# A change to a kernel

A Trainium2 kernel in raw Bass. Each change is traced through the code before it is run; then its result is given, and at the end why.

## The inputs

From the reference program:

~~~python
D_MODEL = 2048
BATCH = 1
SEQ = 512
DEPTH = 1
D_MIX = D_MODEL
POOL_WIDTH = D_MIX // 2
SSM_WIDTH = D_MIX - POOL_WIDTH
POOL_WINDOWS = (2, 4, 8, 16)
N_POOL_GROUPS = len(POOL_WINDOWS)
POOL_GROUP = POOL_WIDTH // N_POOL_GROUPS
SSM_GROUP = 16
N_SSM_GROUPS = SSM_WIDTH // SSM_GROUP
SSM_STATE = 64
PLE_DIM = 256
EPS = 1e-6
DT_MIN = 1e-3
DT_MAX = 1e-1
A_RE_MAX = -1e-4
HEAD_DIM = 128
N_HEADS_TOTAL = D_MODEL // HEAD_DIM
N_HEADS_A = N_HEADS_TOTAL // 2
N_HEADS_B = N_HEADS_TOTAL - N_HEADS_A
DIFF_QK_DIM = HEAD_DIM // 2
WIDTH_A = N_HEADS_A * HEAD_DIM
WIDTH_B = N_HEADS_B * HEAD_DIM
MIX_WIDTH = WIDTH_A + WIDTH_B
IN_PROJ_WIDTH = 3 * WIDTH_A + 3 * WIDTH_B
DILATED_PATTERNS = ((128, 1), (512, 4), (2048, 16))
D_FF = -(-8 * D_MODEL // (3 * 256)) * 256
ROPE_THETA = 10000.0
RMS_EPS = 1e-6
Q_BLOCK = 128
_drawn_inputs = setup_inputs
def setup_inputs(seed=0):
    out = dict(first_inputs(seed))
    for name, value in second_inputs(seed + 1).items():
        if name != "x":
            out[name + "_2"] = value
    return out
def setup_inputs(seed=0):
    import zlib
    import numpy as np
    out = dict(_drawn_inputs(seed))
    spreads = {}
    factors = {'norm_gain': 5.49,
     'pool_scale': 8.0,
     'a_re': 64.0,
     'a_im': 41.984,
     'log_dt': 42.064,
     'b_re': 59.024,
     'b_im': 59.128,
     'c_re': 59.432,
     'c_im': 58.4,
     'final_gain': 2.741,
     'g_pre_attn_2': 3.83,
     'g_out_a_2': 22.126,
     'lambda_k1_2': 4.821,
     'lambda_q2_2': 64.0,
     'lambda_k2_2': 64.0,
     'g_subln_b_2': 24.564,
     'g_post_attn_2': 10.019,
     'g_pre_ffn_2': 2.985,
     'g_post_ffn_2': 11.849,
     'w_ple_gate': 2.99}
    for name, (base, spread) in spreads.items():
        noise = np.random.default_rng([zlib.crc32(name.encode()), seed]).standard_normal(out[name].shape)
        drawn = base * np.exp(spread * noise) if base else spread * noise
        out[name] = __import__('jax').numpy.asarray(drawn.astype(out[name].dtype))
    for name, factor in factors.items():
        out[name] = (out[name] * factor).astype(out[name].dtype)
    return out
~~~

## The kernel

This version passes the check below. Parts that the changes do not touch are left out, as marked.

~~~python
import concourse.bass as bass
from concourse import mybir
from contextlib import ExitStack
import numpy as np
FP32 = mybir.dt.float32
FP32R = mybir.dt.float32r
I32 = mybir.dt.int32
ALU = mybir.AluOpType
ACT = mybir.ActivationFunctionType
AX = mybir.AxisListType
P = 128
S = 512
D = 2048
DT = D // P
TILES = 16
EPS = 1e-6
N_HEADS = 16
# ... lines 18 to 25 left out
U_PG = U_PLE + 2
U_QKV = U_PG + DT
U_OUT2 = U_QKV + 3 * N_HEADS
U_FFN = U_OUT2 + DT
# ... lines 30 to 34 left out
O_PG = O_PLE + DT
O_QKV = O_PG + DT
O_OUT2 = O_QKV + 3 * N_HEADS
O_FFN = O_OUT2 + DT
FFN_OUTS = 2 * FF_CHUNK + DT
READ0 = 4
# ... lines 41 to 46 left out
X_PG = X_PLE + 2
X_QKV = X_PG + DT
X_OUT2 = X_QKV + DT
X_FFN = X_OUT2 + DT
X_HID = X_FFN + DT
ADA_W = 1024
ADA_SLOTS = 4
ADA_PARTS = [(0, 52, 0), (0, 52, 1), (52, 80, 0), (52, 80, 1), (80, 96, 0), (80, 96, 1)]
ADA_CHUNKS = [(k, t, h) for k, (t0, t1, h) in enumerate(ADA_PARTS) for t in range(t0, t1)]
ADA_FIRST = [ADA_CHUNKS.index((k, t0, h)) for k, (t0, t1, h) in enumerate(ADA_PARTS)]
# ... lines 57 to 63 stand in the diff
V_GOA = V_DS + MIX_TILES
V_GSB = V_GOA + 1
V_BADA = V_GSB + 1
V_W = V_BADA + 6 * DT
C_ID, C_ONE = 0, P
# ... lines 69 to 85 left out
BLK = [0, P, 3 * P, 6 * P]
# ... lines 87 to 93 left out
def build(nc, w_units, w_ada, c_row, x_t, p_t, vec_d, con_d, mask_d, ssm_par, ssm_bc, w_pool_d,
# ... lines 95 to 98 left out
    K = 1024
# ... lines 100 to 103 left out
    XH = at("XH", X0, [P, DT, S], FP32R)
    XL = at("XL", X0 + 32 * K, [P, DT, S], FP32R)
# ... lines 106 to 113 left out
    CON = at("CON", T0, [P, C_W])
# ... lines 115 to 127 left out
    IDENT = CON[:, C_ID:C_ID + P]
# ... lines 129 to 176 left out
    QR = at("QR", B0, [P, S])
    KR = at("KR", B0 + 2 * K, [P, S])
    VT = at("VT", B0 + 4 * K, [P, S])
    VS = at("VS", B0 + 6 * K, [P, 4, P])
# ... lines 181 to 193 left out
    with ExitStack() as ctx:
        PS = ctx.enter_context(nc.psum_tensor("PS", [P, 8, S], FP32))
# ... lines 196 to 198 left out
        hi_ready, lo_ready, out_done, out_read = (sem(n) for n in ("hi_ready", "lo_ready", "out_done", "out_read"))
# ... lines 200 to 223 left out
        rope_ready, vt_ready, vtr_done, vs_ready, qk_done = (
            sem(n) for n in ("rope_ready", "vt_ready", "vtr_done", "vs_ready", "qk_done"))
        nm_ready, p_ready, pw_ready, tp_done, pt_ready, pv_done, mix_ready = (
            sem(n) for n in ("nm_ready", "p_ready", "pw_ready", "tp_done", "pt_ready", "pv_done", "mix_ready"))
        ot_ready, ot_squared, ot_normed, ot_rooted, ot_scaled, mt_done = (
            sem(n) for n in ("ot_ready", "ot_squared", "ot_normed", "ot_rooted", "ot_scaled", "mt_done"))
# ... lines 230 to 281 left out
        def _(gp):
# ... lines 283 to 302 left out
            for n in range(N_IN):
                gp.wait_ge(out_read, READ0 + n + 1)
# ... lines 305 to 323 left out
            gp.wait_ge(out_done, N_IN)
# ... lines 325 to 330 left out
            gp.wait_ge(nm_ready, N_HEADS)
# ... lines 332 to 349 left out
        def act_attention(act, prep_hi, ada_row):
            def exps(h, kind):
                act.wait_ge(nm_ready, h + 1)
                maps = 1 if kind == "A" else 2
                scale = P ** -0.5 if kind == "A" else 64 ** -0.5
                for m in range(maps):
                    for b in range(4):
                        w = (b + 1) * P
                        blk = SMX[:, m, BLK[b]:BLK[b] + w]
                        col = 4 * m + b
                        kw = {} if kind == "A" else {"accum_out": SML[:, 16 + col:17 + col]}
                        ins = act.activation(blk, blk, ACT.Exp, bias=SML[:, 8 + col:9 + col],
                                             scale=scale, **kw)
                ins.then_inc(p_ready, 1)
            def pt_copies(h, prev):
                if prev:
                    act.wait_ge(pv_done, h)
                for b in range(4):
                    act.wait_ge(tp_done, 4 * h + b + 1)
                    w = (b + 1) * P
                    act.activation(PT[:, BLK[b]:BLK[b] + w], PS[:, TURN_BANK[b], 0:w], ACT.Copy)\
                       .then_inc(pt_ready, 1)
            def outputs_squared(h):
                act.wait_ge(ot_ready, h + 1)
                for b in range(4):
                    ins = act.activation(OSQ[:, b, :], OT[:, b, :], ACT.Square, accum_out=SML[:, 32 + b:33 + b])
                ins.then_inc(ot_squared, 1)
            def outputs_rooted(h):
                act.wait_ge(ot_normed, h + 1)
                act.activation(SML[:, 36:40], SML[:, 36:40], ACT.Sqrt).then_inc(ot_rooted, 1)
            def mixed(h, kind):
                act.wait_ge(mt_done, h + 1)
                gain = VEC[:, V_GOA:V_GOA + 1] if kind == "A" else SM1[:, 21:22]
                act.activation(row(BB, h), PS[:, 4, :], ACT.Copy, scale=gain).then_inc(mix_ready, 1)
# ... lines 384 to 396 stand in the diff
                    u = 3 * c + k
                    if prev or k:
                        prep_hi(half + (u + 1) // 2, (u + 1) % 2)
                    if not prev and k == 1:
                        act.wait_ge(row_ready, 2)
                        act.activation(R1ROW[:, :], PS[:, 6, :], ACT.Copy).then_inc(row_copied, 1)
                    if k == 0 and turned:
                        outputs_rooted(h - 2)
                    if k == 0 and prev:
                        exps(h - 1, prev)
                    if k == 2 and prev:
                        pt_copies(h - 1, turned)
# ... lines 409 to 422 stand in the diff
            step(0, 1, "A", None)
            with act.Fori(1, 4) as i:
                step(i, 0, "A", "A")
                step(i, 1, "A", "A")
            step(4, 0, "A", "A")
            step(4, 1, "B", "A")
# ... lines 429 to 448 stand in the diff
        def _(act):
            def prep_hi(half, slot):
                act.wait_ge(raw_loaded[slot], 16 * (half + 1))
                act.activation(WH[:, slot, :], RAW[:, slot, :], ACT.Copy).then_inc(hi_ready, 1)
            def input_hi(n):
                if n >= 2:
                    act.wait_ge(out_done, n - 1)
                prep_hi(n // 2, n % 2)
# ... lines 457 to 479 left out
            def kernel_copies(t):
                if t >= 1:
                    act.wait_ge(tz_loaded, 16 * CQ * t)
                for h in range(2):
                    act.wait_ge(k_done, 2 * t + h + 1)
                    ins = act.activation(KS[0:16, 4 * h:4 * h + 4, :],
                                         PS[0:16, 2 + h, :].rearrange("p (g n) -> p g n", g=4), ACT.Copy)
# ... lines 487 to 507 left out
            def state_copy(t):
# ... lines 509 to 511 left out
                act.activation(SL[:, :], PS[:, 6, :], ACT.Copy).then_inc(s_copied, 1)
# ... lines 513 to 538 left out
            for n in range(4, N_IN):
# ... lines 540 to 562 left out
                if n == 31:
# ... lines 564 to 566 left out
                    for t in range(8):
                        act.activation(GH[:, t, :], PROJ[:, t, :], ACT.Copy).then_inc(xh_ready, 1)
# ... lines 569 to 571 left out
            def ada_silu(k):
                act.wait_ge(cb_loaded, 16 * (k + 1))
                act.activation(CB[:, :], CB[:, :], ACT.Silu).then_inc(cb_ready, 1)
            def glu_sigmoid(j):
                act.wait_ge(out_done, O_GLU + 2 * j + 2)
                act.wait_ge(sig_used, j + 1)
                act.activation(SIG[:, j % 2, :], PS[:, 2 * (j % 2) + 1, :], ACT.Sigmoid).then_inc(sig_ready, 1)
            def scan_hi(tiles):
                for t in tiles:
                    act.wait_ge(sig_used, 2 + t + 1)
                    act.activation(XH[:, 8 + t, :], PROJ[:, t, :], ACT.Copy).then_inc(xh_ready, 1)
            for j in range(8):
                if j >= 2:
                    glu_sigmoid(j - 1)
                act.wait_ge(out_done, O_GLU + 2 * j)
# ... lines 587 to 594 left out
                if 2 <= j <= 5:
                    for t in range(2 * j - 4, 2 * j - 2):
                        act.wait_ge(mixed_read, t + 1)
                        act.activation(XH[:, t, :], PGATE[:, t, :], ACT.Copy).then_inc(xh_ready, 1)
# ... lines 599 to 606 left out
            act.wait_ge(out_done, O_OUT)
# ... lines 608 to 618 left out
            for n in range(DT):
# ... lines 620 to 627 left out
                if n == DT - 1:
                    act.wait_ge(ple_loaded, 16)
                    act.wait_ge(ends_freed, 1)
                    for t in range(2):
                        act.activation(XH[:, t, :], SIG[:, t, :], ACT.Copy).then_inc(xh_ready, 1)
                act.wait_ge(out_done, O_OUT + n + 1)
            ada_row(1)
            def gate_hi(tiles):
                for t in tiles:
                    act.wait_ge(out_read, READ0 + O_OUT + t + 1)
                    act.activation(XH[:, t, :], RES[:, t, :], ACT.Copy).then_inc(xh_ready, 1)
            for s in range(2):
                prep_hi(U_PLE // 2 + (s + 1) // 2, (s + 1) % 2)
                gate_hi(range(2 + 7 * s, 9 + 7 * s))
                if s == 1:
                    ada_silu(1)
                act.wait_ge(out_done, O_PLE + 8 * (s + 1))
# ... lines 645 to 648 left out
            for n in range(DT):
                prep_hi((U_PG + n + 1) // 2, (n + 1) % 2)
                if n >= 1:
                    gate_square(n - 1)
                act.wait_ge(out_done, O_PG + n + 1)
# ... lines 654 to 657 left out
            prep_hi(U_QKV // 2, 1)
            token_scales(act, 2, first=True)
            act.dma_start(x2_d, RES[:, :, :]).then_inc(saved, 16)
            act.wait_ge(ada_used, ADA_FIRST[2])
            act.dma_start(MASK[:, :, :], mask_d).then_inc(rope_loaded, 16)
            act.wait_ge(rope_saved, 16)
# ... lines 664 to 672 stand in the diff
                if n == 7:
                    ada_row(3)
                    ada_silu(3)
                if n == DT - 1:
                    act.activation(SPARE, ONES[:, 0:1], ACT.Sqrt)
                act.wait_ge(out_done, O_OUT2 + n + 1)
                act.activation(RES[:, n, :], PS[:, n % 2, :], ACT.Copy, scale=GATE[:, n:n + 1])
                if n >= 2:
                    act.wait_ge(acc_done, DT - 1 + n - 1)
                act.activation(SIG[:, n % 2, :], PS[:, n % 2, :], ACT.Square).then_inc(out_read, 1)
            prep_hi(U_FFN // 2, 1)
# ... lines 684 to 692 left out
            ada_silu(4)
            def ffn(c, first=False, last=False):
                u, o = U_FFN // 2 + FFN_UNITS // 2 * c, O_FFN + FFN_OUTS * c
                for k in range(FFN_UNITS):
                    if not (first and k == 0) and not (last and k == FFN_UNITS - 1):
                        prep_hi(u + (k + 1) // 2, (k + 1) % 2)
                    if last and k == 3:
                        ada_row(5)
                        ada_silu(5)
                    if k < 2 * FF_CHUNK:
                        act.wait_ge(out_done, o + k + 1)
# ... lines 704 to 707 left out
                    elif not last:
                        act.wait_ge(out_done, o + 2 * FF_CHUNK + 4 * (k - 2 * FF_CHUNK + 1))
                    else:
# ... lines 711 to 715 left out
                        for t in range(4 * q, 4 * q + 4):
                            act.wait_ge(out_read, READ0 + o + 2 * FF_CHUNK + t + 1)
# ... lines 718 to 732 left out
        def _(pe):
            def products(slot, tiles, rh, rl, bank, x0, last_use=False):
# ... lines 735 to 744 left out
                ins.then_inc(out_done, 1)
            FULL = [(k, k) for k in range(TILES)]
            def unit(n, slot, o, lists, bank0, banks, x0, rh=XH, rl=XL, last_use=False):
                pe.wait_ge(lo_ready, n + 1)
                for j, tiles in enumerate(lists):
                    pe.wait_ge(out_read, READ0 + o + j - banks + 1)
                    products(slot, tiles, rh, rl, bank0 + j, x0, last_use)
# ... lines 752 to 756 left out
            def paired(u, x, n, x0):
                if x == 0:
                    pe.wait_ge(lo_ready, n + u + 1)
                if u == 0:
                    pe.wait_ge(x_ready, x0 + x + 1)
                wh = WH[:, u, x * P:(x + 1) * P]
                wl = WL[:, u, x * P:(x + 1) * P]
                pe.matmul(PS[:, u, :], wh, XH[:, x, :], start=x == 0, stop=False, skip_group_check=True)
                pe.matmul(PS[:, u, :], wh, XL[:, x, :], start=False, stop=False, skip_group_check=True)
                ins = pe.matmul(PS[:, u, :], wl, XH[:, x, :], start=False, stop=x == TILES - 1,
                                skip_group_check=True)
                if x == TILES - 1:
                    ins.then_inc(out_done, 1)
            def pair(n, o, x0):
                for u in range(2):
                    pe.wait_ge(out_read, READ0 + o + u - 1)
# ... lines 773 to 782 left out
            def token_rows(n, diag, bank):
                pe.wait_ge(diag_ready, n)
                pe.matmul(PS[:, bank, :], ONES, diag, start=True, stop=True).then_inc(row_ready, 1)
# ... lines 786 to 851 left out
            def input_unit(n):
                bank = 2 + n if n in (2, 3) else n % 2
                pe.wait_ge(lo_ready, n + 1)
                if n >= 4:
                    pe.wait_ge(out_read, READ0 + (n - 3 if n < 6 else n - 1))
# ... lines 857 to 882 left out
            for j in range(8):
# ... lines 884 to 887 left out
                for h in range(2):
                    o = O_GLU + 2 * j + h
                    pe.wait_ge(out_read, READ0 + (o - 1 if j == 0 else o - 3))
# ... lines 891 to 893 left out
            with pe.Fori(0, DT // 2 - 1) as i:
                for s in range(2):
                    unit(U_OUT + 2 * i + s, s, O_OUT + 2 * i + s, [FULL], s, 2, X_OUT)
            unit(U_OUT + 14, 0, O_OUT + 14, [FULL], 0, 2, X_OUT)
            unit(U_OUT + 15, 1, O_OUT + 15, [FULL], 1, 2, X_OUT, last_use=True)
            eights = [[(2 * m + k, k) for k in range(2)] for m in range(8)]
            for s in range(2):
                pe.wait_ge(lo_ready, U_PLE + s + 1)
                for m in range(8):
                    pe.wait_ge(out_read, READ0 + O_PLE + 8 * s + m - 3)
                    products(s, eights[m], XH, XL, (m + 2) % 4, X_PLE)
            ends_last = [(t, t) for t in [*range(2, TILES), 0, 1]]
            with pe.Fori(0, DT // 2) as i:
                for s in range(2):
                    unit(U_PG + 2 * i + s, s, O_PG + 2 * i + s, [ends_last], s, 2, X_PG)
            pe.wait_ge(acc_done, DT - 1)
            token_sums(BB[:, 0, :], 0, ONES[:, 0:1], True, False)
            token_sums(ACC2, 4, ONES[:, 0:1], False, False)
            pe.wait_ge(sq_ready, 4 + DT)
# ... lines 913 to 919 stand in the diff
                    for m in range(maps):
                        lo, hi = (0, P) if kind == "A" else (64 * m, 64 * m + 64)
# ... lines 922 to 937 stand in the diff
                for b in range(4):
                    for k in range(b + 1):
                        ins = pe.transpose(PS[:, TURN_BANK[b], k * P:(k + 1) * P],
                                           SMX[:, 0, BLK[b] + k * P:BLK[b] + (k + 1) * P], IDENT)
                    ins.then_inc(tp_done, 1)
            def weighted(h, again):
                if again:
                    pe.wait_ge(mix_ready, h)
                for b in range(4):
                    pe.wait_ge(pt_ready, 4 * h + b + 1)
                    for k in range(b + 1):
                        c = BLK[b] + k * P
                        ins = pe.matmul(PS[:, 4, b * P:(b + 1) * P], PT[:, c:c + P], VS[:, k, :],
                                        start=k == 0, stop=k == b, skip_group_check=True)
                ins.then_inc(pv_done, 1)
            def outputs_turned(h):
                pe.wait_ge(ot_scaled, h + 1)
                for b in range(4):
                    ins = pe.transpose(PS[:, 4, b * P:(b + 1) * P], OT[:, b, :], IDENT)
                ins.then_inc(mt_done, 1)
            def head(i, c, kind, prev, turned):
                h = 2 * i + c
                if not prev:
                    pair(U_QKV, O_QKV, X_QKV)
                    token_rows(2, SIG[:, 0, :], 6)
                    unit(U_QKV + 2, 0, O_QKV + 2, [FULL], 2, 4, X_QKV)
                for k in range(3 if prev else 0):
                    s = (3 * c + k) % 2
                    unit(U_QKV + 3 * h + k, s, O_QKV + 3 * h + k, [FULL], s, 2, X_QKV)
                    if prev and k == 1:
                        weights_turned(h - 1)
                        if turned:
                            outputs_turned(h - 2)
                if prev:
                    weighted(h - 1, turned)
                values_turned(h)
                scores(h, kind, prev)
            head(0, 0, "A", False, False)
            head(0, 1, "A", True, False)
            with pe.Fori(1, 4) as i:
                head(i, 0, "A", True, True)
# ... lines 979 to 1007 stand in the diff
            pe.wait_ge(acc_done, 2 * (DT - 1))
            token_sums(TMP, 0, ONES[:, 0:1], True, False)
            pe.wait_ge(out_read, READ0 + O_FFN)
            token_sums(SIG[:, 1, :], 0, ONES[:, 0:1], False, True).then_inc(ms_ready, 1)
# ... lines 1012 to 1018 left out
            def ffn(c, first):
# ... lines 1020 to 1022 left out
                for k in range(2 if first else 0, 2 * FF_CHUNK):
                    unit(u + k, k % 2, o + k, [FULL], k % 4, 4, X_FFN)
                for k in range(4):
                    unit(u + 2 * FF_CHUNK + k, k % 2, o + 2 * FF_CHUNK + 4 * k, down, 0, 4,
                         X_HID + FF_CHUNK * c, FH, FL)
            ffn(0, True)
            with pe.Fori(1, FF_CHUNKS) as c:
# ... lines 1030 to 1036 left out
        def _(v):
            def prep_lo(n, slot):
                v.wait_ge(hi_ready, n + 1)
                v.tensor_tensor(WL[:, slot, :], RAW[:, slot, :], f32(WH[:, slot, :]), ALU.subtract)\
                 .then_inc(lo_ready, 1)
# ... lines 1042 to 1044 left out
            def token_diag(dst, c):
                v.tensor_tensor(dst.rearrange("p (b n) -> p b n", b=4), IDENT.unsqueeze(1).broadcast_to([P, 4, P]),
# ... lines 1047 to 1073 left out
            def with_ada(unit0, out0, share, chunk, evac, beside):
                for n, k in enumerate(share):
# ... lines 1076 to 1081 left out
                    v.wait_ge(out_done, out0 + n + 1)
                    evac(n, n % 2)
            v.wait_ge(con_loaded, 32)
            v.drain().then_inc(out_read, READ0)
# ... lines 1086 to 1090 left out
            def evac_in(n):
                bank = 2 + n if n in (2, 3) else n % 2
                v.wait_ge(out_done, n + 1)
                if n < SPILL0:
                    v.tensor_tensor(by_step(PROJ[:, n, :]), by_token(PS[:, bank, :]), by_token(RSTD[:, :]), ALU.mult)\
                     .then_inc(out_read, 1)
# ... lines 1097 to 1099 left out
                v.tensor_tensor(SIG[:, n % 2, :], PS[:, bank, :], RSTD[:, :], ALU.mult).then_inc(out_read, 1)
# ... lines 1101 to 1329 left out
            def scan_gated(j):
# ... lines 1331 to 1333 left out
                v.tensor_tensor(TMP[:, :], PS[:, 2 * s, :], SIG[:, s, :], ALU.mult).then_inc(out_read, 2)
# ... lines 1335 to 1360 left out
            def evac_res(o, s):
# ... lines 1362 to 1365 left out
                v.tensor_tensor(RES[:, o, :], PS[:, s, :], BB[:, o, :], ALU.add).then_inc(out_read, 1)
# ... lines 1367 to 1411 left out
            for s in range(2):
                prep_lo(U_PLE + s + 1, (s + 1) % 2)
                for m in range(8):
                    v.wait_ge(out_done, O_PLE + 8 * s + m + 1)
                    v.tensor_copy(BB[:, 8 * s + m, :], PS[:, (m + 2) % 4, :]).then_inc(out_read, 1)
# ... lines 1417 to 1420 left out
            def evac_gate(o, s):
                v.wait_ge(sig_ready, 8 + o + 1)
                v.tensor_tensor(TMP[:, :], SIG[:, s, :], row(BB, o), ALU.mult).then_inc(out_read, 1)
# ... lines 1424 to 1464 left out
            def rope(psum, dst, kind):
                cos, sin = (ROPE[:, 0, :], ROPE[:, 1, :]) if kind == "A" else (ROPE[:, 2, :], ROPE[:, 3, :])
                r = 64 if kind == "A" else 32
                v.tensor_tensor(TMP[:, :], psum, cos, ALU.mult)
                for a in range(0, P, 2 * r):
                    v.tensor_tensor(RT2[a:a + r, :], psum[a + r:a + 2 * r, :], sin[a:a + r, :], ALU.mult)
                    ins = v.tensor_tensor(RT2[a + r:a + 2 * r, :], psum[a:a + r, :], sin[a + r:a + 2 * r, :], ALU.mult)
                ins.then_inc(out_read, 1)
                v.drain()
                return v.tensor_tensor(dst[:, :], TMP[:, :], RT2[:, :], ALU.add)
            def maxima(h, kind):
                v.drain()
                v.wait_ge(qk_done, h + 1)
                v.memset(SML[:, 40:41], 0.0)
                maps = 1 if kind == "A" else 2
                mask = 1 if kind == "A" else 2
                for m in range(maps):
                    for b in range(4):
                        w = (b + 1) * P
                        bank, c = (2 + 3 * m, BLK[b]) if b < 2 else (1 + 3 * m + b, 0)
                        v.tensor_tensor_reduce(SMX[:, m, BLK[b]:BLK[b] + w], PS[:, bank, c:c + w],
                                               MASK[:, mask, S - w:S], 1.0, NEG, ALU.add, ALU.max,
                                               SML[:, 4 * m + b:4 * m + b + 1])
                scale = P ** -0.5 if kind == "A" else 64 ** -0.5
                v.drain()
                v.tensor_scalar(SML[:, 8:8 + 4 * maps], SML[:, 0:4 * maps], -scale, None, ALU.mult)\
                 .then_inc(nm_ready, 1)
            def weights(h, kind, par):
                v.wait_ge(p_ready, h + 1)
                if kind == "A":
                    for b in range(4):
                        w = (b + 1) * P
                        blk = SMX[:, 0, BLK[b]:BLK[b] + w]
                        ins = v.tensor_tensor_reduce(blk, blk, MASK[:, 0, S - w:S], 1.0, 0.0, ALU.mult, ALU.add,
                                                     SML[:, 16 + b:17 + b])
                else:
                    v.reciprocal(SML[:, 28:32], SML[:, 20:24])
                    v.drain()
                    v.scalar_tensor_tensor(out=SML[:, 28:32], in0=SML[:, 28:32], scalar=SM1[:, 20:21],
                                           in1=SML[:, 16:20], op0=ALU.mult, op1=ALU.mult)
                    v.drain()
                    for b in range(4):
                        b0 = SMX[:, 0, BLK[b]:BLK[b] + (b + 1) * P]
                        b1 = SMX[:, 1, BLK[b]:BLK[b] + (b + 1) * P]
                        ins = v.scalar_tensor_tensor(out=b0, in0=b1, scalar=SML[:, 28 + b:29 + b], in1=b0,
                                                     op0=ALU.mult, op1=ALU.add)
                ins.then_inc(pw_ready, 1)
                v.drain()
                v.scalar_tensor_tensor(out=SML[:, 44 + 4 * par:48 + 4 * par], in0=SML[:, 16:20], scalar=EPS,
                                       in1=SML[:, 16:20], op0=ALU.mult, op1=ALU.mult)
            def outputs(h):
                v.wait_ge(pv_done, h + 1)
                v.tensor_copy(OT[:, :, :], PS[:, 4, :].rearrange("p (b n) -> p b n", b=4)).then_inc(ot_ready, 1)
            def outputs_normed(h, par):
                v.drain()
                v.wait_ge(ot_squared, h + 1)
                v.scalar_tensor_tensor(out=SML[:, 36:40], in0=SML[:, 32:36], scalar=1.0 / P,
                                       in1=SML[:, 44 + 4 * par:48 + 4 * par], op0=ALU.mult, op1=ALU.add)                 .then_inc(ot_normed, 1)
            def outputs_scaled(h):
                v.wait_ge(ot_rooted, h + 1)
                v.reciprocal(SML[:, 36:40], SML[:, 36:40])
                v.drain()
                v.tensor_tensor(OT[:, :, :], OT[:, :, :], SML[:, 36:40].unsqueeze(2).broadcast_to([P, 4, P]),
                                ALU.mult).then_inc(ot_scaled, 1)
# ... lines 1529 to 1535 stand in the diff
                if prev:
                    maxima(h - 1, prev)
                for k in range(3):
                    slot = (3 * c + k) % 2
                    if prev:
                        prep_lo(U_QKV + 3 * h + k + 1, (slot + 1) % 2)
                    v.drain()
                    v.wait_ge(out_done, O_QKV + 3 * h + k + 1)
                    if k == 0:
                        if not prev:
                            prep_lo(U_QKV + 2, 0)
                            v.drain()
                        rope(PS[:, slot, :], QR, kind)
                        if prev:
                            weights(h - 1, prev, (c + 1) % 2)
                        if turned:
                            outputs_scaled(h - 2)
                    elif k == 1:
                        rope(PS[:, slot, :], KR, kind).then_inc(rope_ready, 1)
                        if not prev:
                            prep_lo(U_QKV + 3, 1)
                    else:
                        if prev:
# ... lines 1559 to 1571 stand in the diff
                head(i, 0, "A", "A")
                head(i, 1, "A", "A")
            head(4, 0, "B", "A")
            head(4, 1, "B", "B")
# ... lines 1576 to 1599 stand in the diff
                for i in range(sum(ADA_OUT2[:n]), sum(ADA_OUT2[:n + 1])):
                    ada_chunk(ADA_FIRST[2] + i)
                if n == 4:
                    v.wait_ge(xre_loaded, 32)
                    v.wait_ge(row_copied, 1)
# ... lines 1605 to 1608 left out
                if n >= 1:
                    square_added(n - 1, out_read, READ0 + O_OUT2 + n)
# ... lines 1611 to 1613 left out
            def row_scaled(row, tiles):
                w = tiles.stop - tiles.start
                v.tensor_tensor(RES[:, tiles, :], RES[:, tiles, :],
# ... lines 1617 to 1624 left out
            prep_lo(U_FFN + 1, 1)
            token_scales(4)
            modulated(4, BB, RES, 3 * DT, X_FFN, None)
            def ffn(c, first=False, last=False):
                u, o = U_FFN + FFN_UNITS * c, O_FFN + FFN_OUTS * c
                chunk = ADA_FIRST[4]
                for k in range(FFN_UNITS):
                    if not (first and k == 0) and not (last and k == FFN_UNITS - 1):
                        prep_lo(u + k + 1, (k + 1) % 2)
                    if last:
# ... lines 1635 to 1640 left out
                    if k < 2 * FF_CHUNK:
                        v.drain()
                        v.wait_ge(out_done, o + k + 1)
# ... lines 1644 to 1649 left out
                        v.tensor_tensor(FV[:, :], PS[:, k % 4, :], SIG[:, j % 2, :], ALU.mult).then_inc(out_read, 2)
# ... lines 1651 to 1654 left out
                    else:
# ... lines 1656 to 1658 left out
                        for t in range(4 * q, 4 * q + 4):
                            v.wait_ge(out_done, o + 2 * FF_CHUNK + t + 1)
# ... lines 1661 to 1664 left out
                            ins.then_inc(out_read, 1)
# ... lines 1666 to 1680 left out
def constants():
    con = np.zeros((P, C_W), np.float32)
    con[:, C_ID:C_ID + P] = np.eye(P)
    con[:, C_ONE:C_ONE + P] = 1.0
    p = np.arange(P)
    con[:, C_INVA] = 10000.0 ** (-(p % 64) / 64.0)
    con[:, C_INVB] = 10000.0 ** (-(p % 32) / 32.0)
    con[:, C_SGA] = np.where(p < 64, -1.0, 1.0)
    con[:, C_SGB] = np.where(p % 64 < 32, -1.0, 1.0)
    con[:, C_HALF] = np.where(p < SSM_N, 1.0, -1.0)
    con[:, C_EPS] = EPS
    con[:, C_HPI] = TWO_PI / 4
    for g in range(4):
        con[:, C_RC + 16 * g:C_RC + 16 * g + 16] = 1.0 / np.minimum(np.arange(16) + 1, 2 << g)
    con[:, C_IOTA:C_IOTA + 64] = np.arange(64)
    con[:, C_TURN] = np.where(p < SSM_N, 6.283185, -6.283185)
    con[:, C_MAGIC:C_MAGIC + 2] = MAGIC, -MAGIC
    dist = p[:, None] + 3 * P - np.arange(S)[None, :]
    count = (dist >= 0) * ((dist <= 128) * 1.0 + (dist % 4 == 0) + (dist % 16 == 0))
    mask = np.stack([count, np.where(count > 0, 0.0, NEG), np.where(dist >= 0, 0.0, NEG)], 1)
    return con, mask.astype(np.float32)
def tiles(w):
    k, n = w.shape
    return w.reshape(k // P, P, n // P, P).transpose(2, 1, 0, 3)
def columns(v):
    return v.reshape(-1, P).T
def laid_out(a):
    w_in = tiles(a["w_in"][0])
    w_in = np.concatenate([w_in[16:24], w_in[0:8], w_in[8:16], w_in[24:32]])
    glu = tiles(a["w_glu"][0])
    glu = np.concatenate([glu[0:8], glu[8:16]], 2)
    ple = tiles(a["w_ple"][0])
    ple = ple.reshape(2, 8, P, 2, P).transpose(0, 2, 1, 3, 4)
    q = a["w_in_2"][0].reshape(D, 6, 8, P)
    dil = q[:, 0:3].transpose(0, 2, 1, 3).reshape(D, 3 * D // 2)
    qk = q[:, 3:5].reshape(D, 2, 2, 8, 64).transpose(0, 3, 1, 2, 4).reshape(D, 8, 2, P)
    dif = np.concatenate([qk, q[:, 5].reshape(D, 8, 1, P)], 2).reshape(D, 3 * D // 2)
    gate, up = (tiles(a[n][0]).reshape(FF_CHUNKS, FF_CHUNK, 1, P, TILES * P) for n in ("w_gate_2", "w_up_2"))
    gu = np.concatenate([gate, up], 2).reshape(FF_CHUNKS, 2 * FF_CHUNK, P, TILES * P)
# ... lines 1720 to 1726 stand in the diff
    ada = a["w_ada_2"][0].reshape(2, ADA_W, 6 * DT, P).transpose(2, 0, 3, 1)
    ada = np.stack([ada[t, h] for _, t, h in ADA_CHUNKS])
    c_row = np.broadcast_to(a["c_2"][0].reshape(2, 1, ADA_W), (2, P, ADA_W))
    vec = np.concatenate([columns(a[n].reshape(-1)) for n in (
        "norm_gain", "final_gain", "g_pre_attn_2", "g_post_attn_2", "g_pre_ffn_2", "g_post_ffn_2",
        "pool_scale", "d_skip", "g_out_a_2", "g_subln_b_2", "b_ada_2")], 1)
    def twice(x, y):
        return np.concatenate([x, y], 0)
    are, aim = a["a_re"][0].T, a["a_im"][0].T
    par = np.stack([twice(are, are), twice(aim, aim), np.broadcast_to(a["log_dt"][0], (P, SSM_GROUPS))], 1)
    bre, bim = (a[n][0].transpose(1, 0, 2).reshape(SSM_N, -1) for n in ("b_re", "b_im"))
    cre, cim = (a[n][0].transpose(2, 0, 1).reshape(SSM_N, -1) for n in ("c_re", "c_im"))
    lam = np.stack([a[n][0] for n in ("lambda_q1_2", "lambda_k1_2", "lambda_q2_2", "lambda_k2_2")])
    con, mask = constants()
    return [
# ... lines 1742 to 1745 left out
        ("ssm_bc", np.stack([twice(bre, bim), twice(bim, bre), twice(cre, cim), twice(cim, cre)], 1)
         .reshape(P, 4, MIX_TILES, P).transpose(2, 0, 1, 3)),
        ("w_pool", a["w_pool"][0].reshape(4, 2, P, 256).transpose(2, 0, 1, 3)),
        ("lam", np.broadcast_to(lam, (P, 4, 64))),
        ("pos", np.broadcast_to(a["positions_2"][0], (P, S))),
    ]
def kernel(**inputs):
# ... lines 1753 to 1756 left out
    for name, value in laid_out({k: np.asarray(v) for k, v in inputs.items()}):
        value = np.ascontiguousarray(value)
        arrays[name + "_dram"] = value
        args.append(nc.dram_tensor(name + "_dram", value.shape, mybir.dt.from_np(value.dtype),
                                   kind="ExternalInput").ap())
    out = nc.dram_tensor("out_dram", (P, DT, S), FP32, kind="ExternalOutput").ap()
# ... lines 1763 to 1766 left out
    rope = nc.dram_tensor("rope_dram", (P, 4, S), FP32).ap()
    build(nc, *args, out, x2, x3, u, spill, rope)
# ... lines 1769 to 1771 left out
~~~

## The check

Each version is built for the chip and then run in the instruction-level simulator with its race detector on. The run must end, and the outputs must be finite and agree with the reference within bounds. A version can fail by a data race, a semaphore race, a deadlock, NaN or inf, wrong values, a read of memory that it has not written, or a refusal by the build. The simulator fills memory that was never written with NaN and refuses most reads of bytes that still belong to an earlier tile. The race detector takes semaphore waits and drains, with what follows from them, as order. Queue order serves between TensorE's matmuls and transposes, except in the row-tile case below; on another engine it does not order a compute instruction's write after an earlier compute instruction's read, whatever the distance. It also counts as data races, when nothing orders them, two engines on one PSUM bank and 32-partition quadrant, reads included; two matmuls from different row tiles of one tiling mode into one bank and quadrant; and two Pool instructions in which different Q7 cores both read or both write the same 16 partitions, the cores being counted from each operand's start partition. A wait on an engine's compute instruction covers its earlier compute instructions. Most reads of SBUF or PSUM bytes last written under another tensor's name are refused, padding included.

## Change 1, to the kernel above

~~~diff
--- before.py
+++ after.py
@@ -57,7 +57,8 @@
 ADA_OUT, ADA_PG = [4, 3, 3, 3] * 4, [3, 3, 3, 4] * 4
 ADA_OUT2 = [4, 3] * 8
 ADA_FFN = [4] * 8 + [0] * 4
-LAG, LAG_MIX = 5, 2
+LAG = 5
+U_LAST, O_LAST = U_QKV + 42, O_QKV + 42
 V_G1, V_GF, V_GPRE, V_GPOST, V_GPF, V_GPOF = (i * DT for i in range(6))
 V_PS = 6 * DT
 V_DS = V_PS + MIX_TILES
@@ -384,13 +385,13 @@
             def mix_hi(h):
                 act.wait_ge(mix_ready, h + 1)
                 act.activation(XH[:, h, :], BB[:, h, :], ACT.Copy).then_inc(xh_ready, 1)
-            def v_copy(h, prev):
+            def v_copy(h, prev, bank=7):
                 if prev:
                     act.wait_ge(pv_done, h)
                 act.wait_ge(vtr_done, h + 1)
-                act.activation(VS[:, :, :], PS[:, 7, :].rearrange("p (a n) -> p a n", a=4), ACT.Copy)\
+                act.activation(VS[:, :, :], PS[:, bank, :].rearrange("p (a n) -> p a n", a=4), ACT.Copy)\
                    .then_inc(vs_ready, 1)
-            def step(i, c, prev, turned, last=False):
+            def step(i, c, prev, turned):
                 h = 2 * i + c
                 half, o = U_QKV // 2 + 3 * i, O_QKV + 3 * h
                 for k in range(3):
@@ -409,14 +410,7 @@
                     if k == 2 and turned:
                         mixed(h - 2, turned)
                     act.wait_ge(out_done, o + k + 1)
-                if last:
-                    mix_hi(0)
-                    mix_hi(1)
-                    prep_hi(U_OUT2 // 2, 1)
                 v_copy(h, prev)
-                if last:
-                    for t in (2, 3, 4):
-                        mix_hi(t)
                 if prev:
                     outputs_squared(h - 1)
             step(0, 0, None, None)
@@ -429,20 +423,45 @@
             with act.Fori(5, 7) as i:
                 step(i, 0, "B", "B")
                 step(i, 1, "B", "B")
-            step(7, 0, "B", "B")
-            step(7, 1, "B", "B", last=True)
-            for t in range(5, 10):
-                mix_hi(t)
+            prep_hi((U_LAST + 1) // 2, 1)
+            outputs_rooted(12)
+            exps(13, "B")
+            act.wait_ge(out_done, O_LAST + 1)
+            prep_hi((U_LAST + 2) // 2, 0)
+            act.wait_ge(out_done, O_LAST + 2)
+            prep_hi((U_LAST + 3) // 2, 1)
+            pt_copies(13, True)
+            mixed(12, "B")
+            act.wait_ge(out_done, O_LAST + 3)
+            prep_hi((U_LAST + 4) // 2, 0)
+            outputs_squared(13)
+            outputs_rooted(13)
+            exps(14, "B")
+            act.wait_ge(out_done, O_LAST + 4)
+            prep_hi((U_LAST + 5) // 2, 1)
+            pt_copies(14, True)
+            mixed(13, "B")
+            act.wait_ge(out_done, O_LAST + 5)
+            prep_hi(U_OUT2 // 2, 0)
+            v_copy(14, True, bank=0)
             exps(15, "B")
             ada_row(2)
+            outputs_squared(14)
             outputs_rooted(14)
-            for t in range(10, 14):
+            pt_copies(15, True)
+            act.wait_ge(out_done, O_LAST + 6)
+            mix_hi(0)
+            mix_hi(1)
+            mixed(14, "B")
+            v_copy(15, True)
+            for t in range(2, 10):
                 mix_hi(t)
-            mixed(14, "B")
-            mix_hi(14)
-            pt_copies(15, True)
             outputs_squared(15)
+            mix_hi(10)
             outputs_rooted(15)
+            prep_hi(U_OUT2 // 2, 1)
+            for t in range(11, 15):
+                mix_hi(t)
             mixed(15, "B")
             mix_hi(15)
         @block.scalar
@@ -664,9 +683,9 @@
             act.dma_start(ROPE[:, :, :], rope_d).then_inc(rope_loaded, 16)
             modulated_hi(act, BB, 0, 0)
             act_attention(act, prep_hi, ada_row)
+            ada_silu(2)
             act.wait_ge(x_ready, X_FFN)
             act.dma_start(BB[:, :, :], x2_d).then_inc(xre_loaded, 16)
-            ada_silu(2)
             for n in range(DT):
                 if n >= 1:
                     prep_hi((U_OUT2 + n + 1) // 2, (n + 1) % 2)
@@ -913,7 +932,7 @@
             token_sums(BB[:, DT - 1, :], 0, ONES[:, 0:1], False, True)
             token_sums(BB[:, DT - 1, :], 4, GF2[:, DT - 1:DT], False, True).then_inc(ms_ready, 1)
             token_rows(1, TMP[:, :], 7)
-            def scores(h, kind, prev):
+            def scores(h, kind, prev, values=1):
                 pe.wait_ge(rope_ready, h + 1)
                 maps = 1 if kind == "A" else 2
                 for b in range(4):
@@ -922,16 +941,16 @@
                         w = (b + 1) * P
                         bank, c = (2 + 3 * m, BLK[b]) if b < 2 else (1 + 3 * m + b, 0)
                         if bank == 4 and prev:
-                            pe.wait_ge(ot_ready, h)
+                            pe.wait_ge(ot_ready, h - 1 + values)
                         if bank == 7:
-                            pe.wait_ge(vs_ready, h + 1)
+                            pe.wait_ge(vs_ready, h + values)
                         ins = pe.matmul(PS[:, bank, c:c + w], QR[lo:hi, b * P:(b + 1) * P], KR[lo:hi, 0:w],
                                         start=True, stop=True, skip_group_check=True)
                 ins.then_inc(qk_done, 1)
-            def values_turned(h):
+            def values_turned(h, bank=7):
                 pe.wait_ge(vt_ready, h + 1)
                 for b in range(4):
-                    ins = pe.transpose(PS[:, 7, b * P:(b + 1) * P], VT[:, b * P:(b + 1) * P], IDENT)
+                    ins = pe.transpose(PS[:, bank, b * P:(b + 1) * P], VT[:, b * P:(b + 1) * P], IDENT)
                 ins.then_inc(vtr_done, 1)
             def weights_turned(h):
                 pe.wait_ge(pw_ready, h + 1)
@@ -979,29 +998,47 @@
                 head(i, 1, "A", True, True)
             head(4, 0, "B", True, True)
             head(4, 1, "B", True, True)
-            with pe.Fori(5, 8) as i:
+            with pe.Fori(5, 7) as i:
                 head(i, 0, "B", True, True)
                 head(i, 1, "B", True, True)
-            for u in range(2):
-                pe.wait_ge(out_read, READ0 + O_OUT2 + u - 1)
-            for k in range(DT + 1):
-                if k == 8:
+            unit(U_LAST, 0, O_LAST, [FULL], 0, 2, X_QKV)
+            unit(U_LAST + 1, 1, O_LAST + 1, [FULL], 1, 2, X_QKV)
+            weights_turned(13)
+            outputs_turned(12)
+            unit(U_LAST + 2, 0, O_LAST + 2, [FULL], 0, 2, X_QKV)
+            weighted(13, True)
+            scores(14, "B", True, values=0)
+            unit(U_LAST + 3, 1, O_LAST + 3, [FULL], 1, 2, X_QKV)
+            pe.wait_ge(out_read, READ0 + O_LAST + 3)
+            for k in range(DT):
+                if k == 4:
+                    weights_turned(14)
+                    outputs_turned(13)
+                paired(0, k, U_LAST + 4, X_QKV)
+            pe.wait_ge(mix_ready, 14)
+            scores(15, "B", True, values=-1)
+            pe.wait_ge(out_read, READ0 + O_LAST + 4)
+            for k in range(DT):
+                if k == 2:
+                    values_turned(14, bank=0)
+                if k == 7:
+                    pe.wait_ge(vs_ready, 15)
                     pe.wait_ge(nm_ready, N_HEADS)
-                    outputs_turned(14)
+                    weighted(14, True)
+                if k == 13:
+                    weights_turned(15)
+                paired(1, k, U_LAST + 4, X_QKV)
+            outputs_turned(14)
+            values_turned(15)
+            pe.wait_ge(out_read, READ0 + O_OUT2 - 1)
+            for k in range(DT):
+                if k == 2:
+                    pe.wait_ge(vs_ready, N_HEADS)
+                    weighted(15, True)
                 if k == 10:
-                    weights_turned(15)
-                if k == 13:
-                    weighted(15, True)
-                if k == DT - 1:
-                    paired(1, k - LAG_MIX, U_OUT2, X_OUT2)
-                    paired(1, k - LAG_MIX + 1, U_OUT2, X_OUT2)
                     outputs_turned(15)
-                if k < DT:
-                    paired(0, k, U_OUT2, X_OUT2)
-                if LAG_MIX <= k < DT - 1:
-                    paired(1, k - LAG_MIX, U_OUT2, X_OUT2)
-                if k == DT:
-                    paired(1, k - 1, U_OUT2, X_OUT2)
+                paired(0, k, U_OUT2, X_OUT2)
+            unit(U_OUT2 + 1, 1, O_OUT2 + 1, [FULL], 1, 2, X_OUT2)
             with pe.Fori(1, DT // 2) as i:
                 for s in range(2):
                     unit(U_OUT2 + 2 * i + s, s, O_OUT2 + 2 * i + s, [FULL], s, 2, X_OUT2)
@@ -1529,7 +1566,7 @@
             def mix_lo(h):
                 v.wait_ge(xh_ready, X_OUT2 + h + 1)
                 v.tensor_tensor(XL[:, h, :], BB[:, h, :], f32(XH[:, h, :]), ALU.subtract).then_inc(x_ready, 1)
-            def head(i, c, kind, prev, turned=True, last=False):
+            def head(i, c, kind, prev, turned=True):
                 h = 2 * i + c
                 if turned:
                     outputs_normed(h - 2, c)
@@ -1559,13 +1596,8 @@
                             v.wait_ge(vtr_done, h)
                         v.tensor_copy(VT[:, :], PS[:, slot if prev else 2, :]).then_inc(vt_ready, 1)
                         v.drain().then_inc(out_read, 1)
-                if last:
-                    mix_lo(0)
-                    mix_lo(1)
                 if prev:
                     outputs(h - 1)
-                if last:
-                    prep_lo(U_OUT2 + 1, 1)
             head(0, 0, "A", None, False)
             head(0, 1, "A", "A", False)
             with v.Fori(1, 4) as i:
@@ -1576,24 +1608,58 @@
             with v.Fori(5, 7) as i:
                 head(i, 0, "B", "B")
                 head(i, 1, "B", "B")
-            head(7, 0, "B", "B")
-            head(7, 1, "B", "B", last=True)
-            for t in range(2, 5):
+            def values(h, bank, unit):
+                v.wait_ge(vtr_done, h)
+                v.drain()
+                v.wait_ge(out_done, unit)
+                v.tensor_copy(VT[:, :], PS[:, bank, :]).then_inc(vt_ready, 1)
+                v.drain().then_inc(out_read, 1)
+            outputs_normed(12, 0)
+            maxima(13, "B")
+            prep_lo(U_LAST + 1, 1)
+            v.drain()
+            v.wait_ge(out_done, O_LAST + 1)
+            rope(PS[:, 0, :], QR, "B")
+            weights(13, "B", 1)
+            outputs_scaled(12)
+            prep_lo(U_LAST + 2, 0)
+            v.drain()
+            v.wait_ge(out_done, O_LAST + 2)
+            rope(PS[:, 1, :], KR, "B").then_inc(rope_ready, 1)
+            prep_lo(U_LAST + 3, 1)
+            outputs(13)
+            prep_lo(U_LAST + 4, 0)
+            outputs_normed(13, 1)
+            maxima(14, "B")
+            v.wait_ge(out_done, O_LAST + 3)
+            rope(PS[:, 0, :], QR, "B")
+            weights(14, "B", 0)
+            outputs_scaled(13)
+            v.drain()
+            v.wait_ge(out_done, O_LAST + 4)
+            rope(PS[:, 1, :], KR, "B").then_inc(rope_ready, 1)
+            prep_lo(U_LAST + 5, 1)
+            values(14, 0, O_LAST + 5)
+            maxima(15, "B")
+            prep_lo(U_OUT2, 0)
+            outputs(14)
+            weights(15, "B", 1)
+            outputs_normed(14, 0)
+            outputs_scaled(14)
+            values(15, 1, O_LAST + 6)
+            for t in range(5):
                 mix_lo(t)
-            maxima(15, "B")
+            outputs(15)
             for t in range(5, 8):
                 mix_lo(t)
-            outputs_normed(14, 0)
-            for t in range(8, 10):
+            outputs_normed(15, 1)
+            mix_lo(8)
+            outputs_scaled(15)
+            for t in range(9, 13):
                 mix_lo(t)
-            weights(15, "B", 1)
-            outputs_scaled(14)
-            for t in range(10, 15):
+            prep_lo(U_OUT2 + 1, 1)
+            for t in range(13, 16):
                 mix_lo(t)
-            outputs(15)
-            outputs_normed(15, 1)
-            outputs_scaled(15)
-            mix_lo(15)
             for n, k in enumerate(ADA_OUT2):
                 if n >= 1:
                     prep_lo(U_OUT2 + n + 1, (n + 1) % 2)
@@ -1720,7 +1786,9 @@
     down = tiles(a["w_down_2"][0]).reshape(4, 4, P, FF_CHUNKS, FF_CHUNK, P)
     down = down.transpose(3, 0, 2, 1, 4, 5).reshape(FF_CHUNKS, 4, P, TILES * P)
     ffn = np.concatenate([gu, down], 1)
-    parts = [w_in, glu, tiles(a["w_out"][0]), ple, tiles(a["w_ple_gate"][0]), tiles(dil), tiles(dif),
+    dif = tiles(dif)
+    dif = np.concatenate([dif[0:20], dif[21:23], dif[20:21], dif[23:24]])
+    parts = [w_in, glu, tiles(a["w_out"][0]), ple, tiles(a["w_ple_gate"][0]), tiles(dil), dif,
              tiles(a["w_out_2"][0]), ffn]
     units = np.concatenate([w.reshape(-1, P, TILES * P) for w in parts])
     assert len(units) == UNITS
~~~

### Trace

1. Hunks in diff order.
 - Constants: `LAG_MIX` goes; `U_LAST, O_LAST = U_QKV + 42, O_QKV + 42` are new.
 - ACT helpers: `v_copy` gains `bank`; `step` loses `last`.
 - ACT tail for heads 14 and 15 is written out: WH, SMX, SML, PT, VS, XH; hi_ready, p_ready, pt_ready, vs_ready, xh_ready.
 - ACT: `ada_silu(2)` moves ahead of the BB load.
 - PE: `scores` gains `values`, changing the ot_ready and vs_ready thresholds; `values_turned` gains `bank`.
 - PE tail: the Fori stops at 7; six units into banks 0 and 1, with attention steps for heads 12 to 15 in banks 2 to 7 and 0.
 - DVE: `head` loses `last`; the tail is written out with a `values` helper (VT, QR, KR, WL, XL, OT).
 - Host: the `dif` tiles are reordered.

2. Host order. Head 14 holds dif tiles 18, 19, 20 and head 15 holds 21, 22, 23. The new list ends 18, 19, 21, 22, 20, 23. Units U_LAST+0..5 are therefore q14, k14, q15, k15, v14, v15. DVE ropes +0 to QR, +1 to KR, +2 to QR, +3 to KR, then copies +4 and +5 to VT. These agree.

3. WH slots. Head 13's last `prep_hi` makes unit U_LAST, slot 0. The tail makes +1 in slot 1, then +2, +3, +4 after out_done O_LAST+1, +2, +3, each covering the unit two back. +5 follows O_LAST+4, U_OUT2 follows O_LAST+5, and U_OUT2+1 follows O_LAST+6. The halves are (U_LAST+1)//2 = U_LAST/2, (U_LAST+3)//2 = U_LAST/2+1, and so on. Both slot and half match.

4. WL slots. Is `prep_lo(U_LAST + 4, 0)` early, since no out_done O_LAST+3 wait stands before it? `outputs(13)` waits pv_done 14, and `weighted(13, True)` is issued after unit U_LAST+2, so the wait covers that unit. +5 follows out_done O_LAST+4; U_OUT2 follows `values(14, 0, O_LAST + 5)`; U_OUT2+1 follows `values(15, 1, O_LAST + 6)`. Closed.

5. Projection banks. `unit` with banks=2 waits out_read READ0+o-1. Paired +4 waits READ0+O_LAST+3, so q15 has left bank 0. Paired +5 waits READ0+O_LAST+4, so k15 has left bank 1. DVE makes six out_read increments in output order: four ropes, two values. `values_turned(14, bank=0)` waits vt_ready 15, after DVE's copy out of bank 0. The next bank 0 user, U_OUT2, follows PE's `pe.wait_ge(vs_ready, 15)`, after ACT's read. Closed.

6. QR, KR, TMP, RT2. q15 overwrites QR after `maxima(14)`, which waits qk_done 15, so scores(14) has finished. TMP and RT2 are rewritten after drains: those in `outputs_normed(13, 1)` and `maxima(14)` for q15, and explicit ones for the others. Closed.

7. Score banks. For kind B, map 0 uses banks 2, 2, 3, 4 and map 1 uses 5, 5, 6, 7. Bank 4 is also where `weighted(h)` places its result, which DVE reads by `v.tensor_copy(OT[:, :, :], PS[:, 4, :]...)` before `.then_inc(ot_ready, 1)`. outputs(0) raises it to 1, so outputs(13) raises it to 14.
 Middle trip, h=12: `head` issues weighted(11), then scores(12) with values=1. The threshold is 12-1+1 = 12, so outputs(11) has read bank 4. Sound.
 Tail: `weighted(13, True)` and then `scores(14, "B", True, values=0)`. The threshold is 14-1+0 = 13, which is outputs(12). The bank 4 data at this point is weighted(13)'s, whose reader is outputs(13), count 14.

8. Does another wait before that matmul cover outputs(13)?
 - `rope_ready` 15 comes from rope of k14. On DVE, `outputs(13)` stands after that rope and `prep_lo(U_LAST + 3, 1)`. Not covered.
 - `vs_ready` at 14+0 = 14 comes from v_copy(13), which waits pv_done 13 and vtr_done 14. Not covered, and it guards bank 7 only.
 - weighted(13) waits mix_ready 13 and pt_ready up to 56. These precede pv_done 14, for which outputs(13) itself waits, so they cannot follow it.
 - The lo_ready for U_LAST+4, which would cover outputs(13), is awaited only after scores(14).
 Both bodies are printed in full. The b=3 map 0 matmul of scores(14), which writes all 512 columns of bank 4, is therefore unordered against DVE's read of bank 4. The PSUM page of the Trainium skill says that a TensorE write and a VectorE read of the same bank and quadrant must be guarded by a semaphore, since the hardware does not arbitrate. The memory overlap is certain and no chain orders the pair.

9. scores(15), values=-1. Its threshold is 15-1-1 = 13. Here `pe.wait_ge(mix_ready, 14)` stands first: mixed(13) follows mt_done 14, hence outputs_turned(13) and ot_scaled 14, which is after outputs(13) on DVE. weighted(14) has not run. Bank 7's threshold is 14, VS of head 13, which is the last user. Sound. So `values` suits vs_ready in both calls, while the ot_ready expression is one short for head 14, where weighted(13) already stands in the bank.

10. Is there a hang that comes first? For scores(15), PE needs mixed(13), which ACT issues before waiting on O_LAST+5. ACT's v_copy(14) needs vtr_done 15, raised from k=2 of unit +5 after DVE `values(14)`. DVE `maxima(15)` needs qk_done 16, already issued by PE. weighted(14) needs nm_ready 16, given by maxima(15), and pt_ready 60, given before v_copy(14). weights_turned(15) needs pw_ready 16; DVE weights(15) follows outputs(14), whose pv_done 15 comes at k=7. ACT exps(15) needs only nm_ready 16. outputs_turned(14) needs ot_scaled 15, with ACT rooting head 14 before pt_copies(15). values_turned(15) needs VT, copied after vtr_done 15. No cycle appears.

11. SMX, PT, VS, XH. maxima(15) overwrites SMX after qk_done 16, which follows weights_turned(14). pt_copies(15) waits pv_done 15. v_copy(14) waits pv_done 14 and v_copy(15) waits 15. mix_hi begins after out_done O_LAST+6, when X_QKV data is no longer needed. `ada_silu(2)` waits cb_loaded; the cb load's own guard is left out, and the verdict does not depend on it.

12. Weighing. The tail's unit order, slots and remaining handshakes hold. The one fault is bank 4 between outputs(13) on DVE and scores(14) on PE: the wait asks for 13 where 14 is the count that covers the read. It holds on every schedule as a missing order, and nothing found earlier in the run stops the kernel first. Wrong values could follow only if timing made them overlap, so the detector's report ranks first. The forecast is a data race.

Verdict before the run: it fails with a data race (chance of passing: 4 in 100).

### Result

The version failed with a data race.

~~~text
PsumBankConflict: PSUM bank conflict (core 0): DVE READ(PS) and the earlier PE WRITE(PS) both use PSUM bank 4, partitions 0-31, and nothing orders them: the earlier instruction is PE instruction #6673 and engine DVE is only synchronized with PE instructions through #6666.
Prior Instruction I-8583 :  PE Matmult wait:S[ot_ready]>=13 out=[dt.float32@PS_set+2048:[[4096, 128], [1, 512]]] in=[dt.float32@KR_120_set:[[512, 64], [1, 512]], dt.float32@QR_119_set+384:[[512, 64], [1, 128]]] start_tensor_calc=True stop_tensor_calc=True tile_size=(64, 128) tile_position=(0, 0) 
Current Instruction I-12984 : DVE TensorCopy wait:S[pv_done]>=14 out=[dt.float32@OT_127_set:[[512, 128], [1, 512]]] in=[dt.float32@PS_set+2048:[[4096, 128], [1, 512]]]  update:S[ot_ready]++1
~~~

## Trying a fix

Steps 7 and 8 found this. The message's earlier PE write is scores(14) into bank 4 after ot_ready >= 13; its DVE read is outputs(13), waiting pv_done >= 14, whose increment makes ot_ready 14. The repair must require 14 there, without demanding 15 for scores(15).

~~~diff
--- before.py
+++ after.py
@@ -942,5 +942,5 @@
                         bank, c = (2 + 3 * m, BLK[b]) if b < 2 else (1 + 3 * m + b, 0)
                         if bank == 4 and prev:
-                            pe.wait_ge(ot_ready, h - 1 + values)
+                            pe.wait_ge(ot_ready, h + min(values, 0))
                         if bank == 7:
                             pe.wait_ge(vs_ready, h + values)
~~~

The threshold stays h for values=1 and becomes 14 for both scores(14) and scores(15), so outputs(13) is complete before either writes bank 4. No cycle follows: outputs(13) needs weighted(13), issued earlier, and DVE work that needs no later PE instruction. Asking 15 for scores(15) would deadlock before weighted(14). The main remaining risk is a fault in the rewritten tail hidden by this race, perhaps resting on left-out lines. Chance of passing: 84 in 100.

The patched version passed the check.

The pass confirms that 14 suffices at bank 4 and that no hang or hidden fault follows in the simulator; the patched version was not run on a chip. The patch cures the fault. For head 15 the raised count adds no new order, since `pe.wait_ge(mix_ready, 14)` already implies it. The matmul into bank 4 may no longer run before or during the `outputs(13)` read, which was the race; the rest of the change stays.

## Why change 1 failed

The deciding rule, on the PSUM page of the Trainium skill, is that a TensorE write and a VectorE read of one bank and quadrant need a semaphore between them.

Before the change the threshold was h, and `scores(h)` always came after `weighted(h - 1)`, so the wait covered that result's reader, `outputs(h - 1)`.

A chip is exposed too: the matmul may overwrite head 13's output unread, or collide with the read.

The trace in hindsight. The forecast was right, and steps 7 and 8 decided it.

Step 9 is false in "VS of head 13, which is the last user": the last user of bank 7 before `scores(15)` is `scores(14)` (map 1, b=3, bank 1+3+3 = 7), read by `maxima(14)`. `rope_ready` 16 orders that, since k15's rope follows `maxima(14)` on DVE.

Step 12 is false in "Wrong values could follow only if timing made them overlap": a matmul that ends before the read begins also overwrites head 13's output, and the message names the PE write as the earlier of the two.

Step 11 left open the guard of the load behind `ada_silu(2)`, which stands in left-out lines. The patched version's pass in the simulator settles this doubt, and that of a hang in step 10, for the check.

To carry over. When a schedule change moves a matmul group relative to the producer of a shared PSUM bank, recount each bank's reader threshold separately, per call; one offset shared by two semaphores can suit one and be short for the other.
